# A change to a kernel

A Trainium2 kernel in Tile for eight cores. Each change is traced through the code before it is run; then its result is given, and at the end why.

## The inputs

From the reference program:

~~~python
D_MODEL = 1024
BATCH = 1
SEQ = 1024
DEPTH = 2
LRU_WIDTH = D_MODEL
LRU_BLOCKS = 8
LRU_BLOCK = LRU_WIDTH // LRU_BLOCKS
CONV_WIDTH = 4
LRU_C = 8.0
HEAD_DIM = 64
N_Q_HEADS = D_MODEL // HEAD_DIM
N_KV_HEADS = 2
GQA_GROUP = N_Q_HEADS // N_KV_HEADS
ATTN_WIDTH = N_Q_HEADS * HEAD_DIM
KV_WIDTH = N_KV_HEADS * HEAD_DIM
WINDOW = 128
REL_BUCKETS = 32
REL_MAX_DIST = 128
CHUNK = 128
GMLP_WIDTH = 2 * D_MODEL
GMLP_GROUPS = 8
GMLP_GROUP_DIM = GMLP_WIDTH // GMLP_GROUPS
EPS = 1e-6
N_EVEN = (DEPTH + 1) // 2
N_ODD = DEPTH // 2
IN_A_SPLITS = (LRU_WIDTH, LRU_WIDTH, ATTN_WIDTH, KV_WIDTH, KV_WIDTH, ATTN_WIDTH)
IN_A_WIDTH = sum(IN_A_SPLITS)
OUT_A_WIDTH = LRU_WIDTH + ATTN_WIDTH
IN_C_WIDTH = 3 * GMLP_WIDTH
kernel_name = "hybrid_rglru_swa_sink_chunked_gmlp"
~~~

The reference program's inputs, by name, type and shape, before any split over the cores:

~~~text
x: bfloat16 [1, 1024, 1024]
norm_a: bfloat16 [1, 1024]
w_in_a: bfloat16 [1, 1024, 4352]
conv_w: bfloat16 [1, 4, 1024]
conv_b: bfloat16 [1, 1024]
gate_a_w: bfloat16 [1, 8, 128, 128]
gate_a_b: bfloat16 [1, 1024]
gate_x_w: bfloat16 [1, 8, 128, 128]
gate_x_b: bfloat16 [1, 1024]
lru_lambda: bfloat16 [1, 1024]
q_norm_g: bfloat16 [1, 64]
k_norm_g: bfloat16 [1, 64]
sinks: bfloat16 [1, 16]
w_out_a: bfloat16 [1, 2048, 1024]
rel_bias: bfloat16 [32, 16]
norm_c: bfloat16 [1, 1024]
w_in_c: bfloat16 [1, 1024, 6144]
ln_v_g: bfloat16 [1, 2048]
ln_v_b: bfloat16 [1, 2048]
spatial_w: bfloat16 [1, 8, 128, 128]
spatial_b: bfloat16 [1, 8, 128]
w_out_c: bfloat16 [1, 2048, 1024]
~~~

## The kernel

This version passes the check below.

~~~python
import math
import numpy as np
import ml_dtypes
from concourse import mybir
import concourse.bass as bass
from concourse.replica_groups import get_cc_xor_peer_info
BF = mybir.dt.bfloat16
F32 = mybir.dt.float32
ALU = mybir.AluOpType
ACT = mybir.ActivationFunctionType
AX = mybir.AxisListType
EPS = 1e-6
GROUPS = [list(range(8))]
EIGHT = ("core_a", "core_b", "hbm")
def input_shard_spec():
    return {
        "conv_w": (None, None, EIGHT),
        "conv_b": (None, EIGHT),
        "gate_a_w": (None, EIGHT, None, None),
        "gate_a_b": (None, EIGHT),
        "gate_x_w": (None, EIGHT, None, None),
        "gate_x_b": (None, EIGHT),
        "lru_lambda": (None, EIGHT),
    }
def _tables():
    ident = np.eye(128, dtype=np.float32)
    anti = ident[::-1]
    causal = np.triu(np.ones((128, 128), np.float32))
    consts = np.concatenate([ident, anti, causal], 1)
    w = np.arange(384)
    dist = 255 - w
    ok = (dist >= 0) & (dist < 128)
    d = np.where(ok, dist, 0)
    df = np.maximum(d, 1).astype(np.float32)
    large = 16 + (np.log(df / np.float32(16)) / np.float32(math.log(8.0)) * 16).astype(np.int32)
    bucket = np.where(d < 16, d, np.minimum(large, 31))
    hot = np.zeros((33, 384), np.float32)
    hot[bucket[ok], w[ok]] = 1.0
    hot[32, ~ok] = 1.0
    first = np.zeros((8, 1), np.float32)
    first[0] = -1e9
    return consts.astype(ml_dtypes.bfloat16), hot.astype(ml_dtypes.bfloat16), first
def kernel(tc, ins, outs):
    nc = tc.nc
    out = outs[0]
    ins = {k: v[:] for k, v in ins.items()}
    consts_np, hot_np, first_np = _tables()
    consts_d = nc.inline_tensor(consts_np, name="tab_consts")
    hot_d = nc.inline_tensor(hot_np, name="tab_hot")
    first_d = nc.inline_tensor(first_np, name="tab_first")
    pid = nc.sync.partition_id()
    V, S, T, P = nc.vector, nc.scalar, nc.tensor, nc.gpsimd
    with tc.sbuf_pool(name="per", bufs=1) as per:
        def st(shape, dt, name):
            return per.tile(shape, dt, name=name)
        stream = []
        DATA = mybir.DependencyInfo(mybir.DependencyClass.Sync, mybir.DependencyReason.DATA)
        def load(dst, src, after=None):
            i = nc.sync.dma_start(out=dst, in_=src)
            if len(stream) >= 4:
                tc.add_manual_dep(i.ins, stream[-4].ins.name, DATA, reason="throttle")
            if after is not None:
                tc.add_manual_dep(i.ins, after.ins.name, DATA, reason="behind the gather")
            stream.append(i)
        E = mybir.EngineType
        man = tc.manual_schedule(engines={E.PE, E.DVE, E.Activation, E.Pool, E.SP})
        man.__enter__()
        x_own = st([128, 1024], BF, "x_own")
        xr = ins["x"][0]
        load(x_own[:], xr[bass.ds(pid * 128, 128), :])
        woa = [per.tile([128, 2, 1024], BF, name=f"woa{i}", tag=f"woa{i}") for i in range(8)]
        late = [2, 10, 3, 11]
        def wslot(name, i):
            return per.tile([128, 8, 512], BF, name=name, tag=f"wic{i}")
        wts = st([128, 8, 128], BF, "wts")
        bst = st([128, 8], F32, "bst")
        ncg = st([128, 8], F32, "ncg")
        ident = st([128, 384], BF, "ident")
        recvL = st([128, 8, 128], BF, "recvL")
        recvA = st([128, 8, 128], BF, "recvA")
        I128 = ident[:, 0:128]
        J128 = ident[:, 128:256]
        causT = ident[:, 256:384]
        S.dma_start(out=ident[:], in_=consts_d[:])
        pool_a_cm = tc.sbuf_pool(name="pa", bufs=1)
        pa = pool_a_cm.__enter__()
        ps_cm = tc.psum_pool(name="psa", bufs=1)
        ps = ps_cm.__enter__()
        def at(shape, dt, name, bufs=1, tag=None):
            return pa.tile(shape, dt, name=name, bufs=bufs, tag=tag or name)
        def bank(dt=F32):
            return ps.tile([128, 512 if dt == F32 else 1024], dt, name="s", tag="s", bufs=4)
        def wide():
            return ps.tile([128, 1024], F32, name="w", tag="w", bufs=2)
        hT = at([128, 8, 8, 128], BF, "hT")
        recvG = at([128, 8, 128], BF, "recvG")
        coll = tc.collective(replica_groups=GROUPS, shared_outs=[hT[:], recvL[:], recvG[:]], sems=6, stream="a")
        cc = coll.__enter__()
        w_in = ins["w_in_a"][0].rearrange("(k p) n -> p k n", p=128)
        wkv = at([128, 8, 256], BF, "wkv")
        for q in range(2):
            load(wkv[:, q * 4:q * 4 + 4, :], w_in[:, q * 4:q * 4 + 4, 3072:3328])
        x_prev = at([128, 1024], BF, "x_prev", 1, "xp")
        load(x_prev[:], xr[bass.ds(((pid + 7) % 8) * 128, 128), :])
        pm = at([128, 1], F32, "pm")
        nc.sync.dma_start(out=pm[:], in_=first_d[bass.ds(pid, 1), :].broadcast_to([128, 1]))
        wq = [wslot("wq0", 8), wslot("wq1", 0)]
        wa = at([128, 3, 8, 128], BF, "wa")
        def load_q(n, parts):
            for q in parts:
                load(wq[n][:, 2 * q:2 * q + 2], w_in[:, 2 * q:2 * q + 2, 2048 + n * 512:2560 + n * 512])
        def load_a(i, off, after=None):
            load(wa[:, i], w_in[:, :, bass.ds(pid * 128 + off, 128)], after)
        load_q(0, [0, 1, 2, 3])
        prm = at([128, 24], BF, "prm")
        S.dma_start(out=prm[:, 0:8], in_=ins["norm_a"][0].rearrange("(k p) -> p k", p=128))
        relb = at([33, 16], BF, "relb")
        hot = at([33, 384], BF, "hot")
        V.memset(relb[32:33, :], -1e9)
        S.dma_start(out=relb[0:32, :], in_=ins["rel_bias"])
        S.dma_start(out=hot[:], in_=hot_d[:])
        gw = at([128, 256], BF, "gw")
        S.dma_start(out=gw[:, 0:128], in_=ins["gate_a_w"][0, 0])
        S.dma_start(out=gw[:, 128:256], in_=ins["gate_x_w"][0, 0])
        S.dma_start(out=prm[:, 16:20], in_=ins["conv_w"][0].rearrange("w p -> p w"))
        gqk = at([128, 2, 64], BF, "gqk")
        P.dma_start(out=gqk[:, 0], in_=ins["q_norm_g"].broadcast_to([128, 64]))
        P.dma_start(out=gqk[:, 1], in_=ins["k_norm_g"].broadcast_to([128, 64]))
        for i, nm in enumerate(["conv_b", "gate_a_b", "gate_x_b", "lru_lambda"]):
            P.dma_start(out=prm[:, 20 + i:21 + i], in_=ins[nm].rearrange("o p -> p o"))
        prf = at([128, 8], F32, "prf")
        epst = st([128, 3], F32, "epst")
        V.memset(epst[:, 2:3], -0.5)
        six = st([128, 1], F32, "six")
        V.memset(six[:], 1.0 / 16)
        V.memset(epst[:, 0:1], EPS)
        V.memset(epst[:, 1:2], 64 * EPS)
        V.tensor_scalar(prf[:], prm[:, 0:8], 32.0, None, ALU.mult)
        pf = bank()
        T.matmul(pf[0:16, 0:384], lhsT=relb[:], rhs=hot[:], start=True, stop=True)
        fb = at([16, 384], BF, "fb")
        V.tensor_copy(fb[:], pf[0:16, 0:384])
        fd = nc.dram_tensor("bias_rows", [16, 384], BF)
        warm = wide()
        for i in range(6):
            T.matmul(warm[:, 0:384], lhsT=I128, rhs=ident[:], start=True, stop=True)
        def norm_stats(x, both):
            sq = at([128, 1024], BF, "sq", 1, "t2k")
            ssx = at([128, 2], F32, "ssx", 2)
            rsx = at([128, 1], F32, "rsx", 2)
            S.activation(sq[:, 0:512], x[:, 0:512], ACT.Square, accum_out=ssx[:, 0:1])
            if both:
                V.scalar_tensor_tensor(sq[:, 512:1024], x[:, 512:1024], 1.0, x[:, 512:1024], ALU.mult, ALU.mult, accum_out=ssx[:, 1:2])
            else:
                S.activation(sq[:, 512:1024], x[:, 512:1024], ACT.Square, accum_out=ssx[:, 1:2])
            return ssx, rsx
        def norm_pow(ssx, rsx):
            V.scalar_tensor_tensor(rsx[:], ssx[:, 0:1], 1024 * EPS, ssx[:, 1:2], ALU.add, ALU.add)
            P.tensor_tensor(rsx[:], rsx[:], epst[:, 2:3], ALU.pow)
        def norm_diag(rsx):
            rsl = at([128, 1], F32, "rsl", 2)
            dgx = at([128, 2, 128], BF, "dgx", 2)
            rhi = at([128, 1], BF, "rhi", 2)
            V.tensor_copy(rhi[:], rsx[:])
            V.tensor_scalar(dgx[:, 0, :], I128, rsx[:], None, ALU.mult)
            V.tensor_tensor(rsl[:], rsx[:], rhi[:], ALU.subtract)
            V.tensor_scalar(dgx[:, 1, :], I128, rsl[:], None, ALU.mult)
            return dgx
        def norm_mm(x, dgx, pt, q, n):
            for k in range(n):
                kk = q * n + k
                for c in range(2):
                    T.matmul(pt[:, k, :], lhsT=x[:, kk * 128:(kk + 1) * 128], rhs=dgx[:, c, :], start=(k == 0 and c == 0), stop=(k == n - 1 and c == 1))
        def norm_lo(hi, lo, pts):
            for kk in range(8):
                V.scalar_tensor_tensor(lo[:, kk, :], pts[kk], prf[:, kk:kk + 1], hi[:, kk, :], ALU.mult, ALU.subtract)
        hi_o = at([128, 8, 128], BF, "hi_o")
        lo_o = at([128, 8, 128], BF, "lo_o")
        hi_p = at([128, 8, 128], BF, "hi_p", 1, "xap")
        lo_p = at([128, 8, 128], BF, "lo_p", 1, "xbp")
        so = norm_stats(x_own, True)
        norm_pow(*so)
        sp = norm_stats(x_prev, False)
        dgo = norm_diag(so[1])
        pto = [bank()[:, 0:256].rearrange("p (k t) -> p k t", k=2) for _ in range(4)]
        for q in range(4):
            norm_mm(x_own, dgo, pto[q], q, 2)
            ks = slice(2 * q, 2 * q + 2)
            last_hi = V.tensor_tensor(hi_o[:, ks, :], pto[q], prf[:, ks].unsqueeze(2).broadcast_to([128, 2, 128]), ALU.mult)
            sl = hT[:, ks, :, :]
            inc = cc.remote_dma_broadcast_einops(sl, hi_o[:, ks, :], remote_sem=cc.sems[q], repeat="R p k t -> S p k R t")
            cc.wait_inc(cc.sems[q], inc, acquire=[sl])
            if q == 0:
                norm_pow(*sp)
        def queries_mm(pq, n, h, c):
            for k in range(8):
                T.matmul(pq, lhsT=h[:, k, :], rhs=wq[n][:, k, :], start=(k == 0 and c == 0), stop=(k == 7 and c == 1))
        pq0 = wide()[:, 0:512]
        queries_mm(pq0, 0, hi_o, 0)
        dgp = norm_diag(sp[1])
        ptp = wide()[:].rearrange("p (q k t) -> p q k t", q=2, k=4)
        for q in range(2):
            norm_mm(x_prev, dgp, ptp[:, q], q, 4)
        norm_lo(hi_o, lo_o, [pto[kk // 2][:, kk % 2] for kk in range(8)])
        queries_mm(pq0, 0, lo_o, 1)
        for kk in range(8):
            S.activation(hi_p[:, kk, :], ptp[:, kk // 4, kk % 4], ACT.Copy, scale=prf[:, kk:kk + 1])
        norm_lo(hi_p, lo_p, [ptp[:, kk // 4, kk % 4] for kk in range(8)])
        h_own = (hi_o, lo_o)
        h_prev = (hi_p, lo_p)
        load_a(0, 0, last_hi)
        load_a(1, 1024)
        load_q(1, [0, 1, 2, 3])
        P.dma_start(out=fd[:], in_=fb[:])
        snk = at([128, 16], BF, "snk")
        P.dma_start(out=snk[:], in_=ins["sinks"][0:1, :].broadcast_to([128, 16]))
        P.dma_start(out=prm[:, 8:16], in_=ins["norm_c"][0].rearrange("(k p) -> p k", p=128))
        bsb = at([128, 8], BF, "bsb")
        wsn = at([128, 8, 128], BF, "wsn")
        bias = at([128, 16, 256], BF, "bias")
        fap = fd[:]
        for q in range(4):
            load(bias[:, 4 * q:4 * q + 4], bass.AP(fap.tensor, q * 4 * 384, [[1, 128], [384, 4], [1, 256]]))
        load_a(2, 3328)
        def bias_mask(q):
            V.tensor_scalar(bias[:, 4 * q:4 * q + 4, 0:128], bias[:, 4 * q:4 * q + 4, 0:128], pm[:], None, ALU.add)
        w_oa = ins["w_out_a"][0].rearrange("(k p) n -> p k n", p=128)
        w_ic = ins["w_in_c"][0].rearrange("(k p) n -> p k n", p=128)
        w_oc = ins["w_out_c"][0].rearrange("(k p) n -> p k n", p=128)
        for i in range(8):
            for q in range(2):
                load(woa[i][:, q], w_oa[:, 2 * i + q])
        wic = {}
        def load_c(n):
            if n not in late:
                t = wslot(f"wic{n}", n)
                wic[n] = [t[:, 0:4, :], t[:, 4:8, :]]
            for q in range(4):
                load(wic[n][q // 2][:, (q % 2) * 2:(q % 2) * 2 + 2], w_ic[:, 2 * q:2 * q + 2, n * 512:(n + 1) * 512])
        prl = at([128, 16], F32, "prl")
        s2 = at([128, 1], F32, "s2")
        ns2 = at([128, 1], F32, "ns2")
        l1 = at([128, 1], F32, "l1")
        l2 = at([128, 1], F32, "l2")
        hba = at([128, 2], F32, "hba")
        gf = at([128, 64], F32, "gf")
        nsnk = at([128, 16], F32, "nsnk")
        snkf = at([128, 16], F32, "snkf")
        dg = at([128, 4, 128], BF, "dg")
        def derive_1():
            V.tensor_copy(prl[:, 12:16], prm[:, 20:24])
            V.scalar_tensor_tensor(gf[:], gqk[:, 0], 8.0, gqk[:, 1], ALU.mult, ALU.mult)
            lam = prl[:, 15:16]
            V.tensor_scalar(l1[:], lam, -1.0, None, ALU.mult)
            V.tensor_tensor(l2[:], l1[:], lam, ALU.min)
            V.tensor_scalar(hba[:], prl[:, 13:15], 0.5, None, ALU.mult)
            S.activation(l2[:], l2[:], ACT.Exp)
            S.activation(l2[:], l2[:], ACT.Ln, bias=1.0)
        def derive_2():
            V.scalar_tensor_tensor(s2[:], l1[:], 0.0, l2[:], ALU.max, ALU.add)
            V.tensor_scalar(ns2[:], s2[:], -8.0, None, ALU.mult)
            V.tensor_scalar(s2[:], s2[:], -4.0, None, ALU.mult)
            V.tensor_copy(prl[:, 0:12], prm[:, 8:20])
            V.tensor_scalar(nsnk[:], snk[:], -1.0, None, ALU.mult)
            V.tensor_copy(snkf[:], snk[:])
            V.tensor_copy(ncg[:], prl[:, 0:8])
            for k in range(4):
                V.tensor_scalar(dg[:, k, :], I128, prl[:, 8 + k:9 + k], None, ALU.mult)
        kT = at([128, 2, 2, 256], BF, "kT")
        vt = at([128, 2, 2, 72], BF, "vt")
        V.memset(vt[:, :, :, 64:65], 2.0)
        def norm_sq(src, heads):
            w = heads * 64
            sqk = at([128, 512], F32, "sqk", 1, "t2k")
            S.activation(sqk[:, 0:w], src, ACT.Square)
            return sqk
        def norm_red(sqk, heads):
            w = heads * 64
            ss = at([128, 8], F32, "ss", 2)
            V.tensor_reduce(ss[:, 0:heads], sqk[:, 0:w].rearrange("p (a b) -> p a b", a=heads), AX.X, ALU.add)
            V.tensor_scalar(ss[:, 0:heads], ss[:, 0:heads], 64 * EPS, None, ALU.add)
            P.tensor_tensor(ss[:, 0:heads], ss[:, 0:heads], epst[:, 2:3].broadcast_to([128, heads]), ALU.pow)
            return ss[:, 0:heads].unsqueeze(2).broadcast_to([128, heads, 64])
        def inv_norm(src, heads):
            return norm_red(norm_sq(src, heads), heads)
        def keys_mm(h):
            hi, lo = h
            pk = bank()
            for k in range(8):
                T.matmul(pk[:, 0:256], lhsT=hi[:, k, :], rhs=wkv[:, k, :], start=(k == 0), stop=False)
            for k in range(8):
                T.matmul(pk[:, 0:128], lhsT=lo[:, k, :], rhs=wkv[:, k, 0:128], start=False, stop=(k == 7))
            return pk
        def keys_norm(pk, slot):
            rs = inv_norm(pk[:, 0:128], 2)
            S.copy(vt[:, slot, :, 0:64], pk[:, 128:256].rearrange("p (g d) -> p g d", g=2))
            k32 = at([128, 2, 64], F32, "k32", 2)
            kg = at([128, 2, 64], F32, "kg", 2)
            khl = at([128, 2, 2, 2, 64], BF, "khl", 2)
            V.tensor_tensor(kg[:], pk[:, 0:128].rearrange("p (g d) -> p g d", g=2), gf[:].unsqueeze(1).broadcast_to([128, 2, 64]), ALU.mult)
            V.tensor_tensor(k32[:], kg[:], rs, ALU.mult)
            V.tensor_copy(khl[:, :, 0, :, :], k32[:].unsqueeze(2).broadcast_to([128, 2, 2, 64]))
            V.tensor_tensor(khl[:, :, 1, :, :], k32[:].unsqueeze(2).broadcast_to([128, 2, 2, 64]), khl[:, :, 0, :, :], ALU.subtract)
            return khl
        def keys_t(khl, slot):
            pt = bank(BF)
            for g in range(2):
                for c in range(2):
                    T.transpose(pt[:, (g * 2 + c) * 128:(g * 2 + c + 1) * 128], khl[:, g, c].rearrange("p a b -> p (a b)"), I128)
            V.tensor_copy(kT[:, :, :, slot * 128:(slot + 1) * 128], pt[:, 0:512].rearrange("p (g c t) -> p g c t", g=2, c=2))
        qT = [at([128, 8, 128], BF, f"qT{n}") for n in range(2)]
        def queries_scale(pq, rs):
            q32 = at([128, 8, 64], F32, "q32", 1)
            V.tensor_tensor(q32[:], pq.rearrange("p (h d) -> p h d", h=8), rs, ALU.mult)
            return q32
        def queries_split(q32):
            qhl = at([128, 8, 2, 64], BF, "qhl", 1)
            V.tensor_copy(qhl[:, :, 0, :], q32[:])
            V.tensor_tensor(qhl[:, :, 1, :], q32[:], qhl[:, :, 0, :], ALU.subtract)
            return qhl
        def queries_t(n, qhl):
            pt = bank(BF)
            for h in range(8):
                T.transpose(pt[:, h * 128:(h + 1) * 128], qhl[:, h].rearrange("p a b -> p (a b)"), I128)
            V.tensor_copy(qT[n][:].rearrange("p h t -> p (h t)"), pt[:])
        def scores(g):
            sc = wide()
            sv = sc[:].rearrange("p (h j) -> p h j", h=4)
            kg = g // 2
            for b in range(2):
                T.matmul(sv[:, 2 * b:2 * b + 2, :], lhsT=J128, rhs=bias[:, 4 * g + 2 * b:4 * g + 2 * b + 2, :], start=True, stop=False)
                for h in range(2):
                    hd = 4 * g + 2 * b + h
                    for c in range(2):
                        T.matmul(sv[:, 2 * b + h, :], lhsT=qT[hd // 8][:, hd % 8, :], rhs=kT[:, kg, c, :], start=False, stop=(h == 1 and c == 1))
            return sv
        def softmax(g, sv):
            mx = at([128, 4], F32, "mx", 2)
            es = at([128, 4], F32, "es", 2)
            pe = at([128, 4, 256], BF, "pe", 2)
            hs = slice(4 * g, 4 * g + 4)
            V.tensor_reduce(mx[:], sv, AX.X, ALU.max)
            V.scalar_tensor_tensor(mx[:], mx[:], -1.0, nsnk[:, hs], ALU.mult, ALU.min)
            P.tensor_tensor(es[:], mx[:], snkf[:, hs], ALU.add)
            for h in range(4):
                S.activation(pe[:, h, :], sv[:, h, :], ACT.Exp, bias=mx[:, h:h + 1])
            S.activation(es[:], es[:], ACT.Exp)
            return pe, es
        def probs_t(g, pe, on_act=False):
            pp = bank(BF)
            for h in range(4):
                for c in range(2):
                    T.transpose(pp[:, (h * 2 + c) * 128:(h * 2 + c + 1) * 128], pe[:, h, c * 128:(c + 1) * 128], I128)
            pT = at([128, 4, 2, 128], BF, "pT", 2)
            (S.copy if on_act else V.tensor_copy)(pT[:].rearrange("p h c q -> p (h c q)"), pp[:])
            return pT
        def values(g, pT, es):
            kg = g // 2
            po = bank()
            for h in range(4):
                for c in range(2):
                    T.matmul(po[:, h * 72:h * 72 + 65], lhsT=pT[:, h, c, :], rhs=vt[:, c, kg, 0:65], start=(c == 0), stop=(c == 1))
            pov = po[:, 0:288].rearrange("p (h d) -> p h d", h=4)
            rd = at([128, 4], F32, "rd", 2)
            V.scalar_tensor_tensor(rd[:], es[:], 2.0, pov[:, :, 64], ALU.mult, ALU.add)
            V.reciprocal(rd[:], rd[:])
            V.tensor_tensor(yb[:, g * 256:(g + 1) * 256].rearrange("p (h d) -> p h d", h=4), pov[:, :, 0:64], rd[:].unsqueeze(2).broadcast_to([128, 4, 64]), ALU.mult)
        zaT = at([128, 3 + 1024], BF, "zaT")
        V.memset(zaT[:, 0:3], 0.0)
        xa = at([128, 1024], BF, "xa")
        sg = at([128, 1024], BF, "sg")
        ti = at([128, 1024], F32, "ti")
        aa = at([128, 1024], F32, "aa")
        a2 = at([128, 1024], F32, "a2")
        hbuf = a2
        def zmat(m, hh):
            p = bank()
            for k in range(8):
                T.matmul(p[:], lhsT=wa[:, m, k, :], rhs=hT[:, k, hh * 4:hh * 4 + 4, :], start=(k == 0), stop=(k == 7))
            return p
        def gate_t(p):
            tg = at([128, 512], F32, "tg", 1)
            S.activation(tg[:], p[:], ACT.Tanh, scale=0.5)
            return tg
        def gate_m(p, tg, hh, dst):
            V.scalar_tensor_tensor(dst[:, hh * 512:(hh + 1) * 512], tg[:], 1.0, p[:], ALU.add, ALU.mult)
        def gate(p, hh, dst):
            gate_m(p, gate_t(p), hh, dst)
        def lru_in(hh):
            sl = slice(hh * 512, (hh + 1) * 512)
            pxa = bank()
            for k in range(4):
                T.matmul(pxa[:], lhsT=dg[:, k, :], rhs=zaT[:, hh * 512 + k:hh * 512 + k + 512], start=(k == 0), stop=(k == 3))
            S.activation(xa[:, sl], pxa[:], ACT.Identity, bias=prl[:, 12:13])
        def lru_gates(hh):
            sl = slice(hh * 512, (hh + 1) * 512)
            pri = wide()
            pr = pri[:, 0:512]
            pi = pri[:, 512:1024]
            T.matmul(pr, lhsT=gw[:, 0:128], rhs=xa[:, sl], start=True, stop=True)
            T.matmul(pi, lhsT=gw[:, 128:256], rhs=xa[:, sl], start=True, stop=True)
            tr = aa[:, sl]
            S.activation(tr, pr, ACT.Tanh, bias=hba[:, 0:1], scale=0.5)
            S.activation(ti[:, sl], pi, ACT.Tanh, bias=hba[:, 1:2], scale=0.5)
            S.activation(a2[:, sl], tr, ACT.Exp, bias=ns2[:], scale=ns2[:])
            S.activation(tr, tr, ACT.Exp, bias=s2[:], scale=s2[:])
            V.scalar_tensor_tensor(ti[:, sl], ti[:, sl], 1.0, xa[:, sl], ALU.add, ALU.mult)
        def a2a(dst, src, i):
            inc = cc.remote_dma_broadcast_einops(dst, src, remote_sem=cc.sems[i], rearrange="R p S f -> S p R f")
            cc.wait_inc(cc.sems[i], inc, acquire=[dst])
        yb = at([128, 1024], BF, "yb", 1, "xp")
        pk1 = keys_mm(h_own)
        derive_1()
        sq0 = norm_sq(pq0, 8)
        rs0 = norm_red(sq0, 8)
        kh1 = keys_norm(pk1, 1)
        P.dma_start(out=wsn[:], in_=ins["spatial_w"][0].rearrange("g t s -> t g s"))
        P.dma_start(out=bsb[:], in_=ins["spatial_b"][0].rearrange("g t -> t g"))
        pz = [zmat(0, 0)]
        S.copy(zaT[:, 3:515], pz[0][:])
        q0 = queries_scale(pq0, rs0)
        qh0 = queries_split(q0)
        derive_2()
        pz.append(zmat(0, 1))
        S.copy(zaT[:, 515:1027], pz[1][:])
        pk0 = keys_mm(h_prev)
        sgb = at([128, 8, 128], BF, "sgb", 1, "xap")
        yT = at([128, 8, 128], BF, "yT", 1, "xbp")
        yf = yT[:].rearrange("p a b -> p (a b)")
        sgbf = sgb[:].rearrange("p a b -> p (a b)")
        kh0 = keys_norm(pk0, 0)
        lru_in(0)
        lru_in(1)
        queries_t(0, qh0)
        pg0 = zmat(1, 0)
        gate(pg0, 0, sg)
        lru_gates(0)
        lru_gates(1)
        keys_t(kh1, 1)
        keys_t(kh0, 0)
        for q in range(4):
            bias_mask(q)
        pq1 = bank()[:]
        queries_mm(pq1, 1, hi_o, 0)
        queries_mm(pq1, 1, lo_o, 1)
        sq1_ = norm_sq(pq1, 8)
        S.activation(a2[:], a2[:], ACT.Sqrt, bias=six[:], scale=-1.0 / 16)
        def lru_mul(hh):
            sl = slice(hh * 512, (hh + 1) * 512)
            P.tensor_tensor(ti[:, sl], a2[:, sl], ti[:, sl], ALU.mult)
        def lru_scan(hh):
            sl = slice(hh * 512, (hh + 1) * 512)
            V.tensor_tensor_scan(hbuf[:, sl], aa[:, sl], ti[:, sl], 0.0 if hh == 0 else hbuf[:, 511:512], ALU.mult, ALU.add)
        def lru_out(hh):
            sl = slice(hh * 512, (hh + 1) * 512)
            P.tensor_tensor(yf[:, sl], hbuf[:, sl], sg[:, sl], ALU.mult)
        sc = {}
        sm = {}
        pT = {}
        rs1 = norm_red(sq1_, 8)
        sc[0] = scores(0)
        lru_mul(0)
        lru_mul(1)
        sm[0] = softmax(0, sc[0])
        pg1 = zmat(1, 1)
        tg1 = gate_t(pg1)
        q1 = queries_scale(pq1, rs1)
        qh1 = queries_split(q1)
        sc[1] = scores(1)
        sm[1] = softmax(1, sc[1])
        lru_scan(0)
        gate_m(pg1, tg1, 1, sg)
        lru_out(0)
        lru_scan(1)
        lru_out(1)
        a2a(recvL[:], yT[:], 4)
        pb0 = zmat(2, 0)
        tb0 = gate_t(pb0)
        queries_t(1, qh1)
        pT[0] = probs_t(0, sm[0][0], True)
        gate_m(pb0, tb0, 0, sgbf)
        pb1 = zmat(2, 1)
        tb1 = gate_t(pb1)
        values(0, pT[0], sm[0][1])
        sc[2] = scores(2)
        pT[1] = probs_t(1, sm[1][0], True)
        sm[2] = softmax(2, sc[2])
        gate_m(pb1, tb1, 1, sgbf)
        a2a(recvG[:], sgb[:], 5)
        coll.__exit__(None, None, None)
        sc[3] = scores(3)
        values(1, pT[1], sm[1][1])
        sm[3] = softmax(3, sc[3])
        pw = bank(BF)
        for g in range(8):
            T.transpose(pw[:, g * 128:(g + 1) * 128], wsn[:, g, :], I128)
        V.tensor_tensor(wts[:], pw[:].rearrange("p (g t) -> p g t", g=8), causT.unsqueeze(1).broadcast_to([128, 8, 128]), ALU.mult)
        pacc = wide()
        def out_a(src, ks, ns):
            for k in ks:
                for n in ns:
                    T.matmul(pacc[:, n * 512:(n + 1) * 512], lhsT=src[:, k % 8, :], rhs=woa[k // 2][:, k % 2, n * 512:(n + 1) * 512], start=(k == 0), stop=(k == 15))
        out_a(recvL, range(0, 2), range(2))
        pT[2] = probs_t(2, sm[2][0])
        out_a(recvL, range(2, 4), range(2))
        values(2, pT[2], sm[2][1])
        pT[3] = probs_t(3, sm[3][0])
        out_a(recvL, range(4, 6), range(2))
        def att_t(n):
            py = bank(BF)
            for k in range(4):
                T.transpose(py[:, k * 128:(k + 1) * 128], yb[:, (n * 4 + k) * 128:(n * 4 + k + 1) * 128], I128)
            V.tensor_tensor(recvA[:, n * 4:n * 4 + 4, :], py[:, 0:512].rearrange("p (k t) -> p k t", k=4), recvG[:, n * 4:n * 4 + 4, :], ALU.mult)
        att_t(0)
        values(3, pT[3], sm[3][1])
        out_a(recvL, range(6, 8), range(2))
        out_a(recvA, range(8, 12), [0])
        att_t(1)
        V.tensor_copy(bst[:], bsb[:])
        out_a(recvA, range(8, 10), [1])
        for n in [4, 5, 6, 7, 8, 0, 9, 1]:
            load_c(n)
        for i, n in enumerate(late):
            wic[n] = [per.tile([128, 4, 512], BF, name=f"wic{n}_{h}", tag=f"woa{2 * i + h}")[:] for h in range(2)]
        for n in [10, 2, 11, 3]:
            load_c(n)
        pool_a_cm.__exit__(None, None, None)
        with tc.sbuf_pool(name="pc", bufs=1, reuse_waits="tile") as pc:
            def ct(shape, dt, name, bufs=1):
                return pc.tile(shape, dt, name=name, bufs=bufs)
            woc = [ct([128, 16, 256], BF, f"woc{i}") for i in range(4)]
            lng = ct([128, 2048], BF, "lng")
            lnb = ct([128, 2048], BF, "lnb")
            P.dma_start(out=lng[:], in_=ins["ln_v_g"].broadcast_to([128, 2048]))
            P.dma_start(out=lnb[:], in_=ins["ln_v_b"].broadcast_to([128, 2048]))
            for i in range(4):
                for q in range(4):
                    load(woc[i][:, 4 * q:4 * q + 4], w_oc[:, 4 * q:4 * q + 4, i * 256:(i + 1) * 256])
            x1 = st([128, 1024], F32, "x1")
            x1b = ct([128, 1024], BF, "x1b")
            sq1 = ct([128, 512], BF, "sq1")
            ss1 = ct([128, 2], F32, "ss1")
            hc = ct([128, 8, 128], BF, "hc")
            ptx = ps.tile([128, 2048], BF, name="w", tag="w", bufs=2)
            def residual(n):
                sl = slice(n * 512, (n + 1) * 512)
                V.tensor_tensor(x1b[:, sl], pacc[:, sl], x_own[:, sl], ALU.add)
                V.tensor_tensor(x1[:, sl], pacc[:, sl], x_own[:, sl], ALU.add)
            def norm_c_t(n):
                for k in range(4):
                    T.transpose(ptx[:, n * 1024 + k * 128:n * 1024 + (k + 1) * 128], x1b[:, (n * 4 + k) * 128:(n * 4 + k + 1) * 128], I128)
                V.tensor_tensor(hc[:, 4 * n:4 * n + 4, :], ptx[:, n * 1024:n * 1024 + 512].rearrange("p (k t) -> p k t", k=4), ncg[:, 4 * n:4 * n + 4].unsqueeze(2).broadcast_to([128, 4, 128]), ALU.mult)
                S.activation(sq1[:], x1[:, n * 512:(n + 1) * 512], ACT.Square, accum_out=ss1[:, n:n + 1])
            def zmm(p, n, ks):
                for k in ks:
                    T.matmul(p, lhsT=hc[:, k, :], rhs=wic[n][k // 4][:, k % 4, :], start=(k == 0), stop=(k == 7))
            out_a(recvA, range(12, 16), [0])
            residual(0)
            out_a(recvA, range(10, 14), [1])
            norm_c_t(0)
            out_a(recvA, range(14, 16), [1])
            residual(1)
            pv = [bank() for _ in range(4)]
            for n in range(4):
                zmm(pv[n][:], 4 + n, range(0, 4))
                if n == 0:
                    norm_c_t(1)
            rv = ct([128, 1], F32, "rv")
            hr = ct([128, 1], F32, "hr")
            hr2 = ct([128, 1], F32, "hr2")
            V.tensor_tensor(rv[:], ss1[:, 0:1], ss1[:, 1:2], ALU.add)
            V.tensor_scalar(rv[:], rv[:], 1.0 / 1024, EPS, ALU.mult, ALU.add)
            P.tensor_tensor(hr[:], rv[:], epst[:, 2:3], ALU.pow)
            V.scalar_tensor_tensor(hr2[:], hr[:], 0.5, hr[:], ALU.mult, ALU.mult)
            V.tensor_scalar(hr[:], hr[:], 0.5, None, ALU.mult)
            bn = ct([128, 4, 6], F32, "bn")
            for n in range(4):
                zmm(pv[n][:], 4 + n, range(4, 8))
                V.bn_stats(bn[:, n, :], pv[n][:])
            mv = ct([128, 2], F32, "mv")
            V.bn_aggr(mv[:], bn[:].rearrange("p a b -> p (a b)"))
            c1 = ct([128, 1], F32, "c1")
            c0 = ct([128, 1], F32, "c0")
            V.scalar_tensor_tensor(c1[:], rv[:], EPS, mv[:, 1:2], ALU.mult, ALU.add)
            P.tensor_tensor(c1[:], c1[:], epst[:, 2:3], ALU.pow)
            V.scalar_tensor_tensor(c0[:], mv[:, 0:1], -1.0, c1[:], ALU.mult, ALU.mult)
            vn = ct([128, 2048], BF, "vn")
            for n in range(4):
                sl = slice(n * 512, (n + 1) * 512)
                S.activation(vn[:, sl], pv[n][:], ACT.Identity, bias=c0[:], scale=c1[:])
            for n in range(4):
                sl = slice(n * 512, (n + 1) * 512)
                V.tensor_tensor(vn[:, sl], vn[:, sl], lng[:, sl], ALU.mult)
                V.tensor_tensor(vn[:, sl], vn[:, sl], lnb[:, sl], ALU.add)
            yc = ct([128, 2048], BF, "yc")
            ycT = ct([128, 16, 128], BF, "ycT")
            gat = [per.tile([128, 8, w], BF, name=f"gat{n}", tag=f"wic{4 + n}")[:] for n, w in enumerate([256] * 4)]
            oc_cm = tc.collective(replica_groups=GROUPS, shared_outs=gat, sems=4, stream="out")
            oc = oc_cm.__enter__()
            def yc_t(j):
                pt = bank(BF)
                for k in range(4):
                    T.transpose(pt[:, k * 128:(k + 1) * 128], yc[:, (j * 4 + k) * 128:(j * 4 + k + 1) * 128], I128)
                S.copy(ycT[:, j * 4:j * 4 + 4, :], pt[:, 0:512].rearrange("p (k t) -> p k t", k=4))
            for j in range(4):
                sl = slice(j * 512, (j + 1) * 512)
                new = bank if j else wide
                pg, pu = new()[:, 0:512], new()[:, 0:512]
                zmm(pg, 8 + j, range(8))
                tgc = ct([128, 512], F32, "tgc", 2)
                bc = ct([128, 512], F32, "bc", 2)
                S.activation(tgc[:], pg, ACT.Tanh, scale=hr[:])
                zmm(pu, j, range(8))
                psg = bank()
                for g in range(2):
                    gg = 2 * j + g
                    T.matmul(psg[:, g * 256:(g + 1) * 256], lhsT=wts[:, gg, :], rhs=vn[:, gg * 256:(gg + 1) * 256], start=True, stop=True)
                V.scalar_tensor_tensor(tgc[:], tgc[:], 1.0, pg, ALU.add, ALU.mult)
                for g in range(2):
                    gs = slice(g * 256, (g + 1) * 256)
                    V.scalar_tensor_tensor(bc[:, gs], psg[:, gs], bst[:, 2 * j + g:2 * j + g + 1], tgc[:, gs], ALU.add, ALU.mult)
                V.scalar_tensor_tensor(yc[:, sl], pu, hr2[:], bc[:], ALU.mult, ALU.mult)
                if j > 0:
                    yc_t(j - 1)
            ob = ct([128, 1024], BF, "ob")
            ov = out[0].rearrange("(r p) n -> p r n", p=128)
            pieces = [(i * 256, i * 256 + 256) for i in range(4)]
            acc = [wide(), wide(), bank(), bank()]
            def out_c(n, ks):
                for k in ks:
                    T.matmul(acc[n][:, 0:256], lhsT=ycT[:, k, :], rhs=woc[n][:, k, :], start=(k == 0), stop=(k == 15))
            out_c(0, range(0, 12))
            yc_t(3)
            out_c(1, range(0, 12))
            for n, (a, b) in enumerate(pieces):
                out_c(n, range(12 if n < 2 else 0, 16))
                V.tensor_tensor(ob[:, a:b], acc[n][:, 0:256], x1[:, a:b], ALU.add)
            for arm in tc.SwitchCoreId([E.Pool, E.SP], n=128):
                rank = arm.logical % 8
                if rank:
                    peer = get_cc_xor_peer_info(arm.logical, rank, node_id_4=arm.node_id_4)
                    for n, (a, b) in enumerate(pieces):
                        oc.remote_dma(gat[n][:, rank, :], ob[:, a:b], remote_sem=oc.sems[n], pid=peer.peer_pid, routing_id=peer.peer_routing_id, dma_engine_mask=peer.peer_dma_mask)
                else:
                    oc.wait_entry_barrier(synchronizes=gat)
                    total = sum(bin(get_cc_xor_peer_info(arm.logical + r, r, node_id_4=arm.node_id_4).peer_dma_mask).count("1") for r in range(1, 8))
                    for n, (a, b) in enumerate(pieces):
                        oc.wait_inc(oc.sems[n], total, acquire=[gat[n]])
                        nc.sync.dma_start(out=ov[:, 0, a:b], in_=ob[:, a:b])
                        nc.sync.dma_start(out=ov[:, 1:8, a:b], in_=gat[n][:, 1:8, :])
            oc_cm.__exit__(None, None, None)
        man.__exit__(None, None, None)
        ps_cm.__exit__(None, None, None)
~~~

## The check

Each version is built for the chip and then run in the instruction-level simulator with its race detector on. The run must end, and the outputs must be finite and agree with the reference within bounds. A version can fail by a data race, a semaphore race, a deadlock, NaN or inf, wrong values, a read of memory that it has not written, or a refusal by the build. The simulator fills memory that was never written with NaN and refuses most reads of bytes that still belong to an earlier tile. Tile gives a tile its slot at its first write; tiles of one tag take their slots in the order in which the code first writes them, while other ready work may be reordered; a deadlock over slots is found when the kernel is built.

## Change 1, to the kernel above

~~~diff
--- before.py
+++ after.py
@@ -174,10 +174,46 @@
         def norm_lo(hi, lo, pts):
             for kk in range(8):
                 V.scalar_tensor_tensor(lo[:, kk, :], pts[kk], prf[:, kk:kk + 1], hi[:, kk, :], ALU.mult, ALU.subtract)
+        prl = at([128, 16], F32, "prl")
+        s2 = at([128, 1], F32, "s2")
+        ns2 = at([128, 1], F32, "ns2")
+        l1 = at([128, 1], F32, "l1")
+        l2 = at([128, 1], F32, "l2")
+        hba = at([128, 2], F32, "hba")
+        gf = at([128, 64], F32, "gf")
+        nsnk = at([128, 16], F32, "nsnk")
+        snkf = at([128, 16], F32, "snkf")
+        dg = at([128, 4, 128], BF, "dg")
+        def derive_1():
+            V.tensor_copy(prl[:, 12:16], prm[:, 20:24])
+            lam = prl[:, 15:16]
+            V.tensor_scalar(l1[:], lam, -1.0, None, ALU.mult)
+            V.tensor_tensor(l2[:], l1[:], lam, ALU.min)
+            V.tensor_scalar(hba[:], prl[:, 13:15], 0.5, None, ALU.mult)
+        def derive_act():
+            S.activation(l2[:], l2[:], ACT.Exp)
+            S.activation(l2[:], l2[:], ACT.Ln, bias=1.0)
+        def derive_2():
+            V.tensor_copy(prl[:, 8:12], prm[:, 16:20])
+            for k in range(4):
+                V.tensor_scalar(dg[:, k, :], I128, prl[:, 8 + k:9 + k], None, ALU.mult)
+            V.scalar_tensor_tensor(gf[:], gqk[:, 0], 8.0, gqk[:, 1], ALU.mult, ALU.mult)
+        def derive_3():
+            V.scalar_tensor_tensor(s2[:], l1[:], 0.0, l2[:], ALU.max, ALU.add)
+            V.tensor_scalar(ns2[:], s2[:], -8.0, None, ALU.mult)
+            V.tensor_scalar(s2[:], s2[:], -4.0, None, ALU.mult)
+            V.tensor_copy(prl[:, 0:8], prm[:, 8:16])
+            V.tensor_scalar(nsnk[:], snk[:], -1.0, None, ALU.mult)
+            V.tensor_copy(snkf[:], snk[:])
+            V.tensor_copy(ncg[:], prl[:, 0:8])
         hi_o = at([128, 8, 128], BF, "hi_o")
         lo_o = at([128, 8, 128], BF, "lo_o")
         hi_p = at([128, 8, 128], BF, "hi_p", 1, "xap")
         lo_p = at([128, 8, 128], BF, "lo_p", 1, "xbp")
+        vt = at([128, 2, 2, 72], BF, "vt")
+        V.memset(vt[:, :, :, 64:65], 2.0)
+        zaT = at([128, 3 + 1024], BF, "zaT")
+        V.memset(zaT[:, 0:3], 0.0)
         so = norm_stats(x_own, True)
         norm_pow(*so)
         sp = norm_stats(x_prev, False)
@@ -198,10 +234,13 @@
         pq0 = wide()[:, 0:512]
         queries_mm(pq0, 0, hi_o, 0)
         dgp = norm_diag(sp[1])
+        derive_1()
+        derive_act()
         ptp = wide()[:].rearrange("p (q k t) -> p q k t", q=2, k=4)
         for q in range(2):
             norm_mm(x_prev, dgp, ptp[:, q], q, 4)
         norm_lo(hi_o, lo_o, [pto[kk // 2][:, kk % 2] for kk in range(8)])
+        derive_2()
         queries_mm(pq0, 0, lo_o, 1)
         for kk in range(8):
             S.activation(hi_p[:, kk, :], ptp[:, kk // 4, kk % 4], ACT.Copy, scale=prf[:, kk:kk + 1])
@@ -223,7 +262,7 @@
             load(bias[:, 4 * q:4 * q + 4], bass.AP(fap.tensor, q * 4 * 384, [[1, 128], [384, 4], [1, 256]]))
         load_a(2, 3328)
         def bias_mask(q):
-            V.tensor_scalar(bias[:, 4 * q:4 * q + 4, 0:128], bias[:, 4 * q:4 * q + 4, 0:128], pm[:], None, ALU.add)
+            P.tensor_scalar(bias[:, 4 * q:4 * q + 4, 0:128], bias[:, 4 * q:4 * q + 4, 0:128], pm[:], None, ALU.add)
         w_oa = ins["w_out_a"][0].rearrange("(k p) n -> p k n", p=128)
         w_ic = ins["w_in_c"][0].rearrange("(k p) n -> p k n", p=128)
         w_oc = ins["w_out_c"][0].rearrange("(k p) n -> p k n", p=128)
@@ -237,41 +276,10 @@
                 wic[n] = [t[:, 0:4, :], t[:, 4:8, :]]
             for q in range(4):
                 load(wic[n][q // 2][:, (q % 2) * 2:(q % 2) * 2 + 2], w_ic[:, 2 * q:2 * q + 2, n * 512:(n + 1) * 512])
-        prl = at([128, 16], F32, "prl")
-        s2 = at([128, 1], F32, "s2")
-        ns2 = at([128, 1], F32, "ns2")
-        l1 = at([128, 1], F32, "l1")
-        l2 = at([128, 1], F32, "l2")
-        hba = at([128, 2], F32, "hba")
-        gf = at([128, 64], F32, "gf")
-        nsnk = at([128, 16], F32, "nsnk")
-        snkf = at([128, 16], F32, "snkf")
-        dg = at([128, 4, 128], BF, "dg")
-        def derive_1():
-            V.tensor_copy(prl[:, 12:16], prm[:, 20:24])
-            V.scalar_tensor_tensor(gf[:], gqk[:, 0], 8.0, gqk[:, 1], ALU.mult, ALU.mult)
-            lam = prl[:, 15:16]
-            V.tensor_scalar(l1[:], lam, -1.0, None, ALU.mult)
-            V.tensor_tensor(l2[:], l1[:], lam, ALU.min)
-            V.tensor_scalar(hba[:], prl[:, 13:15], 0.5, None, ALU.mult)
-            S.activation(l2[:], l2[:], ACT.Exp)
-            S.activation(l2[:], l2[:], ACT.Ln, bias=1.0)
-        def derive_2():
-            V.scalar_tensor_tensor(s2[:], l1[:], 0.0, l2[:], ALU.max, ALU.add)
-            V.tensor_scalar(ns2[:], s2[:], -8.0, None, ALU.mult)
-            V.tensor_scalar(s2[:], s2[:], -4.0, None, ALU.mult)
-            V.tensor_copy(prl[:, 0:12], prm[:, 8:20])
-            V.tensor_scalar(nsnk[:], snk[:], -1.0, None, ALU.mult)
-            V.tensor_copy(snkf[:], snk[:])
-            V.tensor_copy(ncg[:], prl[:, 0:8])
-            for k in range(4):
-                V.tensor_scalar(dg[:, k, :], I128, prl[:, 8 + k:9 + k], None, ALU.mult)
         kT = at([128, 2, 2, 256], BF, "kT")
-        vt = at([128, 2, 2, 72], BF, "vt")
-        V.memset(vt[:, :, :, 64:65], 2.0)
         def norm_sq(src, heads):
             w = heads * 64
-            sqk = at([128, 512], F32, "sqk", 1, "t2k")
+            sqk = at([128, 512], F32, "sqk", 1, "t2k") if heads == 8 else at([128, 128], F32, "sqk2")
             S.activation(sqk[:, 0:w], src, ACT.Square)
             return sqk
         def norm_red(sqk, heads):
@@ -283,14 +291,14 @@
             return ss[:, 0:heads].unsqueeze(2).broadcast_to([128, heads, 64])
         def inv_norm(src, heads):
             return norm_red(norm_sq(src, heads), heads)
-        def keys_mm(h):
-            hi, lo = h
+        def keys_hi(hi):
             pk = bank()
             for k in range(8):
                 T.matmul(pk[:, 0:256], lhsT=hi[:, k, :], rhs=wkv[:, k, :], start=(k == 0), stop=False)
+            return pk
+        def keys_lo(pk, lo):
             for k in range(8):
                 T.matmul(pk[:, 0:128], lhsT=lo[:, k, :], rhs=wkv[:, k, 0:128], start=False, stop=(k == 7))
-            return pk
         def keys_norm(pk, slot):
             rs = inv_norm(pk[:, 0:128], 2)
             S.copy(vt[:, slot, :, 0:64], pk[:, 128:256].rearrange("p (g d) -> p g d", g=2))
@@ -365,8 +373,6 @@
             V.scalar_tensor_tensor(rd[:], es[:], 2.0, pov[:, :, 64], ALU.mult, ALU.add)
             V.reciprocal(rd[:], rd[:])
             V.tensor_tensor(yb[:, g * 256:(g + 1) * 256].rearrange("p (h d) -> p h d", h=4), pov[:, :, 0:64], rd[:].unsqueeze(2).broadcast_to([128, 4, 64]), ALU.mult)
-        zaT = at([128, 3 + 1024], BF, "zaT")
-        V.memset(zaT[:, 0:3], 0.0)
         xa = at([128, 1024], BF, "xa")
         sg = at([128, 1024], BF, "sg")
         ti = at([128, 1024], F32, "ti")
@@ -409,37 +415,38 @@
             inc = cc.remote_dma_broadcast_einops(dst, src, remote_sem=cc.sems[i], rearrange="R p S f -> S p R f")
             cc.wait_inc(cc.sems[i], inc, acquire=[dst])
         yb = at([128, 1024], BF, "yb", 1, "xp")
-        pk1 = keys_mm(h_own)
-        derive_1()
-        sq0 = norm_sq(pq0, 8)
-        rs0 = norm_red(sq0, 8)
-        kh1 = keys_norm(pk1, 1)
-        P.dma_start(out=wsn[:], in_=ins["spatial_w"][0].rearrange("g t s -> t g s"))
-        P.dma_start(out=bsb[:], in_=ins["spatial_b"][0].rearrange("g t -> t g"))
-        pz = [zmat(0, 0)]
-        S.copy(zaT[:, 3:515], pz[0][:])
-        q0 = queries_scale(pq0, rs0)
-        qh0 = queries_split(q0)
-        derive_2()
-        pz.append(zmat(0, 1))
-        S.copy(zaT[:, 515:1027], pz[1][:])
-        pk0 = keys_mm(h_prev)
+        pk1 = keys_hi(hi_o)
+        keys_lo(pk1, lo_o)
+        pk0 = keys_hi(hi_p)
         sgb = at([128, 8, 128], BF, "sgb", 1, "xap")
         yT = at([128, 8, 128], BF, "yT", 1, "xbp")
         yf = yT[:].rearrange("p a b -> p (a b)")
         sgbf = sgb[:].rearrange("p a b -> p (a b)")
+        sq0 = norm_sq(pq0, 8)
+        kh1 = keys_norm(pk1, 1)
+        rs0 = norm_red(sq0, 8)
+        P.dma_start(out=wsn[:], in_=ins["spatial_w"][0].rearrange("g t s -> t g s"))
+        P.dma_start(out=bsb[:], in_=ins["spatial_b"][0].rearrange("g t -> t g"))
+        for q in range(4):
+            bias_mask(q)
+        pz = [zmat(0, 0)]
+        S.copy(zaT[:, 3:515], pz[0][:])
+        pz.append(zmat(0, 1))
+        S.copy(zaT[:, 515:1027], pz[1][:])
+        keys_lo(pk0, lo_p)
+        lru_in(0)
         kh0 = keys_norm(pk0, 0)
-        lru_in(0)
+        q0 = queries_scale(pq0, rs0)
+        qh0 = queries_split(q0)
+        derive_3()
+        pg0 = zmat(1, 0)
         lru_in(1)
         queries_t(0, qh0)
-        pg0 = zmat(1, 0)
         gate(pg0, 0, sg)
         lru_gates(0)
-        lru_gates(1)
         keys_t(kh1, 1)
         keys_t(kh0, 0)
-        for q in range(4):
-            bias_mask(q)
+        lru_gates(1)
         pq1 = bank()[:]
         queries_mm(pq1, 1, hi_o, 0)
         queries_mm(pq1, 1, lo_o, 1)
@@ -495,17 +502,16 @@
         for g in range(8):
             T.transpose(pw[:, g * 128:(g + 1) * 128], wsn[:, g, :], I128)
         V.tensor_tensor(wts[:], pw[:].rearrange("p (g t) -> p g t", g=8), causT.unsqueeze(1).broadcast_to([128, 8, 128]), ALU.mult)
-        pacc = wide()
-        def out_a(src, ks, ns):
+        pacc = [wide()[:, 0:512], wide()[:, 0:512]]
+        def out_a(src, ks, n):
             for k in ks:
-                for n in ns:
-                    T.matmul(pacc[:, n * 512:(n + 1) * 512], lhsT=src[:, k % 8, :], rhs=woa[k // 2][:, k % 2, n * 512:(n + 1) * 512], start=(k == 0), stop=(k == 15))
-        out_a(recvL, range(0, 2), range(2))
+                T.matmul(pacc[n], lhsT=src[:, k % 8, :], rhs=woa[k // 2][:, k % 2, n * 512:(n + 1) * 512], start=(k == 0), stop=(k == 15))
+        out_a(recvL, range(0, 4), 0)
         pT[2] = probs_t(2, sm[2][0])
-        out_a(recvL, range(2, 4), range(2))
+        out_a(recvL, range(4, 8), 0)
         values(2, pT[2], sm[2][1])
         pT[3] = probs_t(3, sm[3][0])
-        out_a(recvL, range(4, 6), range(2))
+        out_a(recvL, range(0, 4), 1)
         def att_t(n):
             py = bank(BF)
             for k in range(4):
@@ -513,11 +519,11 @@
             V.tensor_tensor(recvA[:, n * 4:n * 4 + 4, :], py[:, 0:512].rearrange("p (k t) -> p k t", k=4), recvG[:, n * 4:n * 4 + 4, :], ALU.mult)
         att_t(0)
         values(3, pT[3], sm[3][1])
-        out_a(recvL, range(6, 8), range(2))
-        out_a(recvA, range(8, 12), [0])
+        out_a(recvL, range(4, 8), 1)
+        out_a(recvA, range(8, 12), 0)
         att_t(1)
         V.tensor_copy(bst[:], bsb[:])
-        out_a(recvA, range(8, 10), [1])
+        out_a(recvA, range(8, 12), 1)
         for n in [4, 5, 6, 7, 8, 0, 9, 1]:
             load_c(n)
         for i, n in enumerate(late):
@@ -541,24 +547,23 @@
             sq1 = ct([128, 512], BF, "sq1")
             ss1 = ct([128, 2], F32, "ss1")
             hc = ct([128, 8, 128], BF, "hc")
-            ptx = ps.tile([128, 2048], BF, name="w", tag="w", bufs=2)
             def residual(n):
                 sl = slice(n * 512, (n + 1) * 512)
-                V.tensor_tensor(x1b[:, sl], pacc[:, sl], x_own[:, sl], ALU.add)
-                V.tensor_tensor(x1[:, sl], pacc[:, sl], x_own[:, sl], ALU.add)
+                V.tensor_tensor(x1b[:, sl], pacc[n], x_own[:, sl], ALU.add)
+                V.tensor_tensor(x1[:, sl], pacc[n], x_own[:, sl], ALU.add)
             def norm_c_t(n):
+                ptx = bank(BF)
                 for k in range(4):
-                    T.transpose(ptx[:, n * 1024 + k * 128:n * 1024 + (k + 1) * 128], x1b[:, (n * 4 + k) * 128:(n * 4 + k + 1) * 128], I128)
-                V.tensor_tensor(hc[:, 4 * n:4 * n + 4, :], ptx[:, n * 1024:n * 1024 + 512].rearrange("p (k t) -> p k t", k=4), ncg[:, 4 * n:4 * n + 4].unsqueeze(2).broadcast_to([128, 4, 128]), ALU.mult)
+                    T.transpose(ptx[:, k * 128:(k + 1) * 128], x1b[:, (n * 4 + k) * 128:(n * 4 + k + 1) * 128], I128)
+                V.tensor_tensor(hc[:, 4 * n:4 * n + 4, :], ptx[:, 0:512].rearrange("p (k t) -> p k t", k=4), ncg[:, 4 * n:4 * n + 4].unsqueeze(2).broadcast_to([128, 4, 128]), ALU.mult)
                 S.activation(sq1[:], x1[:, n * 512:(n + 1) * 512], ACT.Square, accum_out=ss1[:, n:n + 1])
             def zmm(p, n, ks):
                 for k in ks:
                     T.matmul(p, lhsT=hc[:, k, :], rhs=wic[n][k // 4][:, k % 4, :], start=(k == 0), stop=(k == 7))
-            out_a(recvA, range(12, 16), [0])
+            out_a(recvA, range(12, 16), 0)
             residual(0)
-            out_a(recvA, range(10, 14), [1])
+            out_a(recvA, range(12, 16), 1)
             norm_c_t(0)
-            out_a(recvA, range(14, 16), [1])
             residual(1)
             pv = [bank() for _ in range(4)]
             for n in range(4):
~~~

### Trace

1. Hunks in order.
 - The derive helpers and their tiles move up and split into `derive_1`, `derive_act`, `derive_2`, `derive_3`. `vt`, `zaT` and their memsets move up.
 - The calls of `derive_1`, `derive_act` and `derive_2` land among the norm work.
 - `bias_mask` goes from V to P.
 - The key squares get their own tag `sqk2`, [128,128] F32.
 - `keys_mm` splits into `keys_hi` and `keys_lo`.
 - The middle section is reordered (tags s, w, ss, khl, xap, xbp).
 - `pacc` becomes two `w` tiles, and `out_a` takes one n.
 - `ptx` moves from tag `w` to tag `s`.

2. Parameters: is each written before its first read?
 - `derive_1` reads `prm[:, 20:24]`, filled by four P DMAs above it; it writes prl 12:16, l1, l2 and hba.
 - `derive_act` turns l2 into Exp, then Ln.
 - `derive_2` reads `prm[:, 16:20]` (S DMA above) and gqk (P DMAs above); it writes prl 8:12, dg and gf.
 - `derive_3` reads l1, l2, `prm[:, 8:16]` and snk, whose DMAs stand before the call.
 - Readers: gf in `keys_norm(pk1, 1)`, dg and prl 12 in `lru_in(0)`, s2/ns2/hba in `lru_gates(0)`, nsnk/snkf in `softmax(0, ...)`, ncg in `norm_c_t`. All follow their writers, and all 16 prl columns are covered (0:8, 8:12, 12:16).

3. Early memsets. `V.memset(zaT[:, 0:3], 0.0)` and the `vt` column 64 memset touch columns that the later S copies do not (3:515, 515:1027; 0:64). `lru_in(0)` reads up to 3+512 = 515, `lru_in(1)` up to 1027; both copies precede both calls.

4. `P.tensor_scalar` on `bias`. The operands are SBUF bf16 with a [128,1] F32 pointer, so no PSUM operand is involved, which is the limit the Trainium skill sets on GpSimd. Could P wait on itself? The bias loads on SP need `fd`, filled by `P.dma_start(out=fd[:], in_=fb[:])` earlier on P. The loads ahead of them wait on `last_hi`, on older loads or on a fresh slot (`wic0`). Nothing there needs a P instruction after the masks. The reader, `scores(0)`, comes later on PE and Tile orders it by the tile. Closed.

5. Engine order is the code's order because of `manual_schedule`. So a slot request whose earlier holders have all had their last reader in the code cannot cycle. Tag `s`, 4 slots:
 - pf is released by the fb copy; the four pto by `norm_lo(hi_o, ...)`, before pk1.
 - pk1, pk0: 2 live. `keys_norm(pk1, 1)` ends pk1 before pz0.
 - pz0 with pk0: 2. pz1: at most 2, since the copy of pz0 precedes it.
 - pxa of `lru_in(0)` with pk0: 2. `keys_norm(pk0, 0)` ends pk0.
 - pg0, pxa, and pt of `queries_t`: at most 2 or 3. `gate` ends pg0.
 - The keys_t banks and pq1 are then nearly alone. The first stretch closes.

6. Tag `w`, 2 slots: warm, pq0, ptp (warm has no reader). `lru_gates(0)` comes after `queries_scale(pq0, rs0)` and after the ptp reads, so both are free. The two `pri` tiles, then sc0 to sc3, each follow the softmax of the tile two back. `pacc[0]` is first written after `softmax(3, ...)`, so it takes sc2's slot and `pacc[1]` takes sc3's. Both live until `residual`. Is another wide tile written between? probs_t, values and att_t all call `bank`, and `ptx` no longer uses `w`. The next wides are pg and pu at j=0, after both residuals.

7. `s` in the tail. ptx0 is written, then read by the hc multiply. First writes then run pv0, ptx1 (inside n == 0), pv1, pv2, pv3. When pv3 arrives, pv0, pv1, pv2 hold three slots and ptx1 the fourth. Does its release need pv3? It needs V's `hc[:, 4:8]` multiply, which needs the transposes of x1b half 1, which need `residual(1)`; all are earlier in V and PE order. V's `bn_stats` comes after. No cycle.

8. Accumulation. pacc[0] gets k 0-3, 4-7, 8-11, 12-15 and pacc[1] the same, start at 0 and stop at 15. Each lies in a bank of its own. `out_a(recvA, range(8, 12), 0)` needs recvA 0:4 from `att_t(0)`, and 12-15 needs `att_t(1)`; both precede. pk0 stays open over two zmats, but those write other banks. By the Trainium skill's PSUM page `start` clears bits only in its own bank, so `keys_lo(pk0, lo_p)` with start=False adds correctly.

9. Reused tags.
 - `yT` (xbp) is named before `keys_lo(pk0, lo_p)` reads lo_p. The slot passes at the first write, in `lru_out(0)`, far later. `sgb` over hi_p is likewise first written after the last hi_p read.
 - `ss` bufs 2: keys1, rs0, keys0 (over keys1, already consumed by k32), then rs1 after `queries_scale(pq0, rs0)`.
 - khl has 2 slots, for kh1 and kh0.
 - t2k: sq0 stays live across `keys_norm(pk1, 1)`, which now uses `sqk2` instead; under the old tag this order would have locked. Closed by the hunk.

10. woa reuse. `load_c(11)` waits on woa6 and woa7, which PE reads later in `out_a(recvA, range(12, 16), ...)`. Those matmuls wait on recvA, pacc and the loads of woa6 and woa7, nothing queued on SP behind that load.

11. SBUF space, bytes per partition padded to 32.
 - per: 2048 + 32768 + 65536 + 2048 + 64 + 768 + 4096 + 64 + x1 4096 = 111488.
 - pa up to the hi/lo tiles: hT 16384, recvG 2048, wkv 4096, xp 2048, pm 32, wa 6144, prm 64, relb 32, hot 768, gw 512, gqk 256, prf 32, fb 768, t2k 2048, ssx/rsx/rsl/rhi 256, dgx 1024, hi/lo 8192 = 44704.
 - snk/bsb 64, wsn 2048, bias 8192, prl and scalars 224, gf 256, nsnk/snkf 128, dg 1024, kT 2048, vt 576, sqk2 512, ss 64 bring it to 59840.
 - k32/kg/khl 4096, qT 4096, q32/qhl 4096, mx/es 128, pe/pT 8192, rd 64, zaT 2080, xa/sg 4096, ti/aa/a2 12288, tg 2048 bring it to 101024.
 - Total 212512 against about 212,800: about 300 spare, even with x1 counted beside pa. The skill gives the limit only as about 208 KiB, and whether the collective takes SBUF is not printed, so some risk stays.

12. Weighing. No certain fault appears. The riskiest new access is ptx1 between pv0 and pv3 on tag `s`, closed by the hc multiply that frees it before pv3's first matmul. Next is the 512 bytes of `sqk2`, which fit by the sum. The forecast is a pass, with a build refusal over space as the leading alternative.

Verdict before the run: it passes the check (chance of passing: 83 in 100).

### Result

The version passed the check.

## Why change 1 passed

A near version deadlocked:

~~~text
concourse.bass_interp.DeadlockException: Deadlock detected!
Tile sqk_401 (needed by I-402, InstActivation from kernel.py::283) is waiting for a slot of tag 't2k' of pool 'pa' (bufs=1); all of that tag's slots are held by sqk_399.
Tile wic0_884 (needed by I-885, InstDMACopy from kernel.py::59) is waiting for a slot of tag 'wic0' (without tag= or offset=, a tile's tag is its name) of pool 'per' (bufs=1); all of that tag's slots are held by wq1_137.
If the tiles on a line above must be live at the same time, raise bufs= for their tag or give some of them another tag.
[cut]
~~~

From that version to this one:

~~~diff
--- before.py
+++ after.py
@@ -280,5 +280,5 @@
         def norm_sq(src, heads):
             w = heads * 64
-            sqk = at([128, 512], F32, "sqk", 1, "t2k")
+            sqk = at([128, 512], F32, "sqk", 1, "t2k") if heads == 8 else at([128, 128], F32, "sqk2")
             S.activation(sqk[:, 0:w], src, ACT.Square)
             return sqk
~~~

The tightest place is the square buffer. The order is now `sq0 = norm_sq(pq0, 8)`, `kh1 = keys_norm(pk1, 1)`, `rs0 = norm_red(sq0, 8)`, so `sq0` is still unread when `keys_norm` makes its own square.

In the near version both squares took the single slot of tag `t2k`. The Activation of the key square then waits for the slot of `sq0`. That slot is freed only by the `V.tensor_reduce` in `norm_red(sq0, 8)`. On VectorE this reduce stands behind the reduce inside `keys_norm`, which needs the very square that is waiting. Under `tc.manual_schedule` the engines keep the written order, so the wait closes on itself.

The message fits: `sqk_401`, needed by an `InstActivation`, waits for `t2k`, held by `sqk_399`. These are likely the key square and `sq0`. The `wic0_884` line is likely a consequence: `wq1` holds that slot until `queries_mm(pq1, 1, ...)`, which stands later.

The line `if heads == 8 else at([128, 128], F32, "sqk2")` gives the key square its own slot and cuts the cycle. The starting kernel shared `t2k` safely because `rs0 = norm_red(sq0, 8)` stood before `keys_norm(pk1, 1)`. The rule comes from the code's tags and order, and the message confirms it.

On a chip. No chip run of this version is shown, and a pass in the simulator leaves that open.

The trace in hindsight. The forecast was right. Step 9 decided it: "`sq0` stays live across `keys_norm(pk1, 1)`, which now uses `sqk2` instead; under the old tag this order would have locked"; the near version's message agrees.

Step 6 is false in "The two `pri` tiles, then sc0 to sc3, each follow the softmax of the tile two back": that holds for sc2 and sc3. The `pri` tiles follow `pq0` and `ptp`, and sc0 and sc1 follow the `pri` tiles, whose readers are the Tanh activations in `lru_gates`. The conclusion stands.

The sum in step 11 recounts to 212512 bytes, about 300 under about 212,800; the doubt over whether the collective takes SBUF rested on unprinted lines, and the pass settles that the build found room.

To carry over. When the engines keep the written order, as under `tc.manual_schedule`, and a reorder moves the reader of a tile past the first write of another tile with the same single-slot tag, check whether that reader stands behind an instruction that needs the second tile; if it does, give the two separate slots or move the reader back.
